# A change to a kernel

A Trainium2 kernel in raw Bass. Each change is traced through the code before it is run; then its result is given, and at the end why.

## The inputs

From the reference program:

~~~python
D_MODEL = 1024
BATCH = 1
SEQ = 2048
DEPTH = 2
GRID_W = 64
CTX_LEN = 256
N_MIXERS = 2
N_A = (DEPTH + 1) // 2
N_B = DEPTH // 2
N_HEADS = 8
NOPE_DIM = 128
ROPE_DIM = 64
V_DIM = 128
Q_LORA = 384
KV_LORA = 256
ATTN_W = N_HEADS * V_DIM
MLA_IN = Q_LORA + KV_LORA + ROPE_DIM + ATTN_W
ROPE_BASE = 10000.0
Q_BLOCK = 128
CONV_W = D_MODEL
CONV_K = 31
CONV_PAD = CONV_K // 2
EPS = 1e-6
kernel_name = "hybrid_mla_conformer_prefix_dit"
_drawn_inputs = setup_inputs
def setup_inputs(seed: int = 0) -> dict:
    key = jax.random.key(seed)
    ks = iter(jax.random.split(key, 32))
    f32 = jnp.float32
    def nrm(shape, scale):
        return jax.random.normal(next(ks), shape, f32) * scale
    d = D_MODEL
    return {
        "x": nrm((BATCH, SEQ, d), 1.0),
        "c": nrm((BATCH, d), 1.0),
        "ctx": nrm((BATCH, CTX_LEN, d), 1.0),
        "c_ctx": nrm((d,), 1.0),
        "w_mod": nrm((DEPTH, d, 3 * d), 0.3 * d ** -0.5),
        "b_mod": nrm((DEPTH, 3 * d), 0.01),
        "g_pre": 1.0 + nrm((DEPTH, d), 0.02),
        "g_post": 1.0 + nrm((DEPTH, d), 0.02),
        "mla_w_in": nrm((N_A, d, MLA_IN), d ** -0.5),
        "mla_g_q": 1.0 + nrm((N_A, Q_LORA), 0.02),
        "mla_w_uq": nrm((N_A, Q_LORA, N_HEADS * (NOPE_DIM + ROPE_DIM)), Q_LORA ** -0.5),
        "mla_g_kv": 1.0 + nrm((N_A, KV_LORA), 0.02),
        "mla_w_ukv": nrm((N_A, KV_LORA, N_HEADS * (NOPE_DIM + V_DIM)), KV_LORA ** -0.5),
        "mla_w_o": nrm((N_A, ATTN_W, d), ATTN_W ** -0.5),
        "cv_w_in": nrm((N_B, d, 3 * CONV_W), d ** -0.5),
        "cv_w_dw": nrm((N_B, CONV_K, 1, CONV_W), CONV_K ** -0.5),
        "cv_b_dw": nrm((N_B, CONV_W), 0.01),
        "cv_g_ln": 1.0 + nrm((N_B, CONV_W), 0.02),
        "cv_b_ln": nrm((N_B, CONV_W), 0.01),
        "cv_w_o": nrm((N_B, CONV_W, d), CONV_W ** -0.5),
    }
def setup_inputs(seed=0):
    import zlib
    import numpy as np
    out = dict(_drawn_inputs(seed))
    spreads = {}
    factors = {'ctx': 5.01,
     'c_ctx': 3.106,
     'b_mod': 3.262,
     'g_pre': 8.0,
     'g_post': 8.0,
     'mla_g_q': 8.0,
     'mla_g_kv': 8.0,
     'cv_b_dw': 46.778,
     'cv_g_ln': 35.909,
     'cv_b_ln': 64.0}
    for name, (base, spread) in spreads.items():
        noise = np.random.default_rng([zlib.crc32(name.encode()), seed]).standard_normal(out[name].shape)
        drawn = base * np.exp(spread * noise) if base else spread * noise
        out[name] = __import__('jax').numpy.asarray(drawn.astype(out[name].dtype))
    for name, factor in factors.items():
        out[name] = (out[name] * factor).astype(out[name].dtype)
    return out
~~~

## The kernel

This version passes the check below. Parts that the changes do not touch are left out, as marked.

~~~python
import itertools
from contextlib import ExitStack
import numpy as np
import concourse.bass as bass
from concourse import mybir
F32 = mybir.dt.float32
F32R = mybir.dt.float32r
ALU = mybir.AluOpType
ACT = mybir.ActivationFunctionType
AXX = mybir.AxisListType.X
P = 128
D = 1024
KD = D // P
SEQ, CTX = 2048, 256
TOK = SEQ + CTX
BLK = 512
NBLK = SEQ // BLK
HEADS, NOPE, ROPE, VDIM = 8, 128, 64, 128
QL, KVL = 384, 256
KQ, KKV = QL // P, KVL // P
CONV_K, PAD = 31, 15
PHASES = 8
CCH = P // PHASES
NCOL = SEQ // PHASES
# ... lines 25 to 28 left out
NKT = TOK // P
# ... lines 30 to 54 left out
def placed(nc, name, shape, dtype, at):
    with ExitStack() as st:
        if at:
            st.enter_context(nc.sbuf_tensor("to_" + name, [P, at // 4], F32))
        return st.enter_context(nc.sbuf_tensor(name, shape, dtype))
# ... lines 60 to 112 left out
def root_mean(nc, net, out, sums, n):
    return nc.scalar.activation(out, sums, ACT.Sqrt, scale=1.0 / n, bias=net.eps[:])
def split3(nc, out, whi, wlo, xhi, xlo, first, last):
    nc.tensor.matmul(out, whi, xhi, start=first, stop=False)
    nc.tensor.matmul(out, whi, xlo, start=False, stop=False)
    return nc.tensor.matmul(out, wlo, xhi, start=False, stop=last)
def scale_rows(nc, net, l, streams):
    scale = 3 * KD * l + KD
# ... lines 121 to 132 left out
def front(nc, net):
    R = BLK // P
# ... lines 135 to 165 left out
    with nc.cleanup_on_exit(), ExitStack() as st:
# ... lines 167 to 170 left out
        whi, wlo = sb("whi", [P, 3, D], F32R), sb("wlo", [P, 3, D], F32R)
        lat = sb("lat", [P, MR * D])
        rs = sb("rs", [P, 2, BLK])
# ... lines 174 to 194 left out
        ps = st.enter_context(nc.psum_tensor("fr_ps", [P, 4, BLK], F32))
        T = st.enter_context(nc.psum_tensor("fr_T", [P, 2, BLK], F32))
# ... lines 197 to 225 left out
        def parts(which):
            return {"kv": (KQ, KKV, BLK), "q": (0, KQ, BLK), "c": (KQ, KKV, CTX)}[which]
# ... lines 228 to 320 left out
        def _(pe):
            def transposes(b, k):
# ... lines 323 to 329 left out
                for r in range(tiles):
                    mm = nc.tensor.transpose(T[:, n % 2, r * P:(r + 1) * P], xt[:, r, k * P:(k + 1) * P], net.ident[:])
# ... lines 332 to 343 left out
            for g, (t, name) in enumerate(seq):
# ... lines 345 to 348 left out
                for o, (kind, i, e, w, ctx) in enumerate(outs[g], first_out[g]):
# ... lines 350 to 354 left out
                    if kind in ("R", "G", "C"):
                        hb = 0 if ctx else hs
                        for k in range(KD):
# ... lines 358 to 365 left out
                            mm = split3(nc, out, whi[:, ws, c], wlo[:, ws, c], hhi[hb][:, k, 0:w], hlo[hb][:, k, 0:w],
                                        k == 0, k == KD - 1)
                    elif kind == "val":
                        n = slice(i * P, (i + 1) * P)
                        for k in range(KKV):
                            c = slice(k * BLK, (k + 1) * BLK)
                            a, b = (chi[:, k, n], clo[:, k, n]) if ctx else (xhi[:, KV0 + k, n], xlo[:, KV0 + k, n])
                            mm = split3(nc, out, a, b, whi[:, ws, c], wlo[:, ws, c], k == 0, k == KKV - 1)
                    else:
                        kc, x0 = (KKV, KV0) if kind == "key" else (KQ, 0)
                        for k in range(kc):
                            c = slice((e * kc + k) * P, (e * kc + k + 1) * P)
                            a, b = (chi[:, k], clo[:, k]) if ctx else (xhi[:, x0 + k], xlo[:, x0 + k])
                            mm = split3(nc, out, whi[:, ws, c], wlo[:, ws, c], a, b, k == 0, k == kc - 1)
# ... lines 380 to 393 left out
        def _(act):
# ... lines 395 to 414 left out
            def modulated(b, k):
# ... lines 416 to 422 left out
                nc.scalar.activation(tmp[:, n % 2, 0:tiles * P], T[:, n % 2, 0:tiles * P], ACT.Identity,
                                     scale=amul[:, 0, k, s:s + 1], bias=mod[:, k, s:s + 1]).then_inc(s_h, 1)
# ... lines 425 to 534 left out
        def normalise(eng, r):
            return eng.tensor_scalar(xt[:, r], xt[:, r], rx[:, r:r + 1], None, ALU.mult)
        @block.vector
        def _(dve):
            def inverse(b):
                dve.wait_ge(s_rt, b + 1)
                r = rx[:, 0:hid[b][2]]
                nc.vector.reciprocal(r, r).then_inc(s_rx, 1)
                if b:
                    dve.wait_ge(s_rx, b + 1)
                    for r in by_vector(b):
                        normalise(nc.vector, r).then_inc(s_xv, 1)
# ... lines 547 to 694 left out
def attention(nc, net):
# ... lines 696 to 701 left out
    with nc.cleanup_on_exit(), ExitStack() as st:
        sb = lambda n, s, d=F32: st.enter_context(nc.sbuf_tensor("at_" + n, s, d))
        prob = sb("prob", [P, 2, QT, TOK])
        vhi, vlo = sb("vhi", [P, NKT, VDIM], F32R), sb("vlo", [P, NKT, VDIM], F32R)
# ... lines 706 to 725 left out
        S = st.enter_context(nc.psum_tensor("at_S", [P, NCHUNK, BLK], F32))
        T = st.enter_context(nc.psum_tensor("at_T", [P, 2, BLK], F32))
# ... lines 728 to 832 left out
        def _(pe):
# ... lines 834 to 852 left out
            def transposes(h, j, n):
# ... lines 854 to 866 left out
                if kt == "den":
                    pe.wait_ge(s_dg, b * QT + QT)
                    nc.tensor.matmul(out, ones[:], dghi[:, j % 2], start=True, stop=False)
                    mm = nc.tensor.matmul(out, ones[:], dglo[:, j % 2], start=False, stop=True)
                else:
                    if kt % (BLK // P) == 0:
                        pe.wait_ge(s_exp, b * (QT * NCHUNK) + ((QT - 1) * NCHUNK + kt // (BLK // P) + 1))
                    for i in range(QT):
                        mm = nc.tensor.transpose(out[:, i * P:(i + 1) * P], prob[:, j % 2, i, kt * P:(kt + 1) * P],
# ... lines 876 to 920 left out
            def step(h, j, n):
# ... lines 922 to 943 left out
        def _(act):
# ... lines 945 to 976 left out
            def high(h, j, n):
                b = index(h, j)
                act.wait_ge(s_tr, h * (SLOTS * NBH) + (n + SLOTS * j + 1))
                kt = slots[n]
                if kt == "den":
                    if not (isinstance(b, int) and b == 0):
                        act.wait_ge(s_gden, b)
                    dst = den[:]
                else:
                    if not (isinstance(b, int) and b == 0 and kt < 3):
                        act.wait_ge(s_mm, b * NKT + (kt - 2))
                    dst = pthi[:, kt % 3]
                nc.scalar.activation(dst, T[:, (n + SLOTS * j) % 2], ACT.Copy).then_inc(s_hi, 1)
                if isinstance(b, int) and b == HEADS * NBH - 1:
                    if n == min(W_HIGH):
                        act.wait_ge(s_tr, b * SLOTS)
                    if n in W_HIGH:
                        w_o0_high(nc, net, act, W_HIGH[n])
                    if n == O_HIGH:
                        heads_high(nc, net, act, 0)
# ... lines 997 to 1048 left out
        def _(dve):
# ... lines 1050 to 1079 left out
            def denominator(h, j, i):
# ... lines 1081 to 1091 left out
                nc.vector.tensor_scalar(dghi[:, j % 2, i * P:(i + 1) * P], net.ident[:], rl[:, i % 2:i % 2 + 1], None,
                                        ALU.mult).then_inc(s_dghi, 1)
            def low(h, j, n):
                kt = slots[n]
                if kt != "den":
                    dve.wait_ge(s_hi, h * (SLOTS * NBH) + (n + SLOTS * j + 1))
                    nc.vector.tensor_tensor(ptlo[:, kt % 3], T[:, (n + SLOTS * j) % 2], pthi[:, kt % 3].bitcast(F32),
                                            ALU.subtract).then_inc(s_lo, 1)
# ... lines 1100 to 1104 left out
            def output(h, j):
# ... lines 1106 to 1110 left out
                nc.vector.tensor_tensor(og[:, j % 2], O[:], gden[:], ALU.mult).then_inc(s_og, 1)
# ... lines 1112 to 1170 left out
            for l in range(2):
                gate = 3 * KD * l + 2 * KD
                nc.vector.tensor_tensor(gp[:, l * KD:(l + 1) * KD], net.mod[:, gate:gate + KD, 0], net.gpost[:, l],
                                        ALU.mult).then_inc(s_gp, 1)
# ... lines 1175 to 1178 left out
        def _(pool):
            def gate(h, j):
# ... lines 1181 to 1185 left out
                nc.gpsimd.tensor_tensor(gden[:], den[:], gst[:, j % 2], ALU.mult).then_inc(s_gden, 1)
# ... lines 1187 to 1196 left out
            def diagonal_low(h, j, i):
# ... lines 1198 to 1201 left out
                nc.gpsimd.tensor_tensor(dgx[:], net.ident[:], rl[:, i % 2:i % 2 + 1].to_broadcast([P, P]),
                                        ALU.mult).then_inc(s_dgx, 1)
                pool.wait_ge(s_dgx, t + 1)
                nc.gpsimd.tensor_tensor(dglo[:, j % 2, i * P:(i + 1) * P], dgx[:],
                                        dghi[:, j % 2, i * P:(i + 1) * P].bitcast(F32), ALU.subtract).then_inc(s_dg, 1)
# ... lines 1207 to 1225 left out
def attn_out(nc, net):
    W = 256
    TB = W // P
    NT = SEQ // P
    R = BLK // P
    W_HIGH, W_LOW = 7, 4
    with nc.cleanup_on_exit(), ExitStack() as st:
        sb = lambda n, s, at: placed(nc, "ao_" + n, s, F32, at)
        whi, wlo, ohi, olo = net.w0hi, net.w0lo, net.o_hi, net.o_lo
# ... lines 1235 to 1240 left out
        ps = st.enter_context(nc.psum_tensor("ao_ps", [P, 3, D], F32))
        T = st.enter_context(nc.psum_tensor("ao_T", [P, 2, BLK], F32))
        s_x, s_st, s_hst = net.sems("ao_x_in", 4), net.sems("ao_stored", 2), net.sems("ao_h_stored", 4)
        s_wlo, s_olo = net.s_w0lo, net.s_olo
        (s_gp, s_y, s_ss, s_rt, s_rs, s_tmp, s_x1, s_sx, s_rtx, s_rx, s_xn, s_T, s_h,
         s_Tl) = (net.sem("ao_" + n) for n in (
             "gp", "y", "ss", "rt", "rs", "tmp", "x1", "sx", "rtx", "rx", "xn", "T", "h",
# ... lines 1248 to 1250 left out
        L = NBLK - 1
        HK = KD // 2
        EARLY = HK + 1
# ... lines 1254 to 1260 left out
        def _(sp):
# ... lines 1262 to 1269 left out
            sp.dma_start(gp[:], net.gp_flat[0:1, :].to_broadcast([P, D])).then_inc(s_gp, 16)
            for n in range(4):
                load_x(n)
            for n in range(NT):
                if n % TB == 0 and n and n // TB + 1 < NT // TB:
                    p = n // TB + 1
                    sp.wait_ge(s_y, n)
                    j = p * W // BLK
# ... lines 1278 to 1282 left out
                for spot in ((n - 1, 1), (n, 0)):
                    t, ks = turned(*spot)
                    for k in ks:
# ... lines 1286 to 1295 left out
        def _(act):
            def stat(n):
                act.wait_ge(s_y, n + 1)
                if n:
                    act.wait_ge(s_sx, n)
                nc.scalar.activation(junk[:], ps[:, n % 3], ACT.Square, accum_out=ss[:, n:n + 1]).then_inc(s_ss, 1)
                act.wait_ge(s_ss, n + 1)
                root_mean(nc, net, rr[:, n:n + 1], ss[:, n:n + 1], D).then_inc(s_rt, 1)
            def stat_x1(n):
# ... lines 1305 to 1308 left out
                root_mean(nc, net, rx[:, n:n + 1], sx[:, n:n + 1], D).then_inc(s_rtx, 1)
            def modulated(t, k):
# ... lines 1311 to 1316 left out
                nc.scalar.activation(to, T[:, n % 2, 0:w], ACT.Identity, scale=amul[:, 1, k, 0:1],
# ... lines 1318 to 1321 left out
            for n in range(NT):
                if n % TB and n // TB and n // TB + 1 < NT // TB:
                    heads_high(nc, net, act, n // TB + 1)
                t, ks = turned(n, 0)
                for k in ks:
                    modulated(t, k)
                stat(n)
                t, ks = turned(n, 1) if n + 1 < NT else (L, range(EARLY))
                for k in ks:
# ... lines 1331 to 1335 left out
            for k in range(HK):
                nc.scalar.activation(hlast[:, k, BLK - P:BLK], ps[:, 1, k * P:(k + 1) * P], ACT.Identity,
                                     scale=amul[:, 1, k, 0:1], bias=mod[:, 3 * KD + k, 0:1])
        @block.vector
        def _(dve):
            def residual(n):
                dve.wait_ge(s_rt, n + 1)
                nc.vector.reciprocal(rr[:, n:n + 1], rr[:, n:n + 1]).then_inc(s_rs, 1)
                dve.wait_ge(s_rs, n + 1)
                nc.vector.scalar_tensor_tensor(out=tmp[:], in0=ps[:, n % 3], scalar=rr[:, n:n + 1], in1=gp[:],
                                               op0=ALU.mult, op1=ALU.mult).then_inc(s_tmp, 1)
# ... lines 1347 to 1351 left out
            def normalise(n):
                dve.wait_ge(s_rtx, n + 1)
                nc.vector.reciprocal(rx[:, n:n + 1], rx[:, n:n + 1]).then_inc(s_rx, 1)
                dve.wait_ge(s_rx, n + 1)
                if n >= 2 * R:
                    dve.wait_ge(s_T, (n // R - 1) * KD)
                nc.vector.tensor_scalar(xn[:, n % (2 * R)], ob[:, n % 2], rx[:, n:n + 1], None, ALU.mult).then_inc(s_xn, 1)
# ... lines 1359 to 1362 left out
            for n in range(NT):
# ... lines 1364 to 1366 left out
                normalise(n)
            dve.wait_ge(s_Tl, 2)
            for k in range(HK, KD):
                nc.vector.tensor_scalar(hlast[:, k, BLK - P:BLK], ps[:, 1, k * P:(k + 1) * P], amul[:, 1, k, 0:1],
                                        mod[:, 3 * KD + k, 0:1], ALU.mult, ALU.add)
        @block.tensor
        def _(pe):
            def transposes(t, k):
# ... lines 1375 to 1378 left out
                for r in range(width(t) // P):
                    mm = nc.tensor.transpose(T[:, n % 2, r * P:(r + 1) * P],
                                             xn[:, t % 2 * R + r, k * P:(k + 1) * P], net.ident[:])
                mm.then_inc(s_T, 1)
            for n in range(NT):
# ... lines 1384 to 1386 left out
                p, tok = n // TB % 2, slice((n % TB) * P, (n % TB + 1) * P)
                for h in range(2):
                    c = slice(h * BLK, (h + 1) * BLK)
                    for k in range(KD):
                        if n == 0 and h == 0:
                            pe.wait_ge(s_wlo, k + 1)
                        mm = split3(nc, ps[:, n % 3, c], ohi[:, p, k, tok], olo[:, p, k, tok],
                                    whi[:, k, c], wlo[:, k, c], k == 0, k == KD - 1)
                    if h == 1:
                        mm.then_inc(s_y, 1)
                    t, ks = turned(n, h)
                    for k in ks:
# ... lines 1399 to 1402 left out
            for half in range(2):
                for k in range(half * HK, (half + 1) * HK):
                    mm = nc.tensor.transpose(ps[:, 1, k * P:(k + 1) * P], xn[:, (NT - 1) % (2 * R), k * P:(k + 1) * P],
                                             net.ident[:])
                mm.then_inc(s_Tl, 1)
def conv_in(nc, net, hhi, hlo, z0, zs, qs):
    GROUPS = D // P
    CH = P // CCH
    with nc.cleanup_on_exit(), ExitStack() as st:
# ... lines 1412 to 1415 left out
        whi, wlo = sb("whi", [P, 3, D], F32R), sb("wlo", [P, 3, D], F32R)
# ... lines 1417 to 1428 left out
        ps = st.enter_context(nc.psum_tensor("ci_ps", [P, 8, BLK], F32))
# ... lines 1430 to 1432 left out
        (s_const, s_pad, s_taps, s_whi, s_wlo, s_ab, s_g, s_sig, s_mul, s_thi, s_tlo, s_uhi, s_ulo, s_bhi, s_blo, s_cv,
         s_z, s_zero, s_z0, s_d, s_zs, s_dsq, s_qs) = (net.sem("ci_" + n) for n in (
             "const", "pad", "taps", "whi", "wlo", "ab", "g", "sig", "mul", "thi", "tlo", "uhi", "ulo", "bhi", "blo",
# ... lines 1436 to 1449 left out
        def banded(t):
            return (t.rearrange("p (j f) -> p j f", j=OFFS).unsqueeze(2).to_broadcast([P, OFFS, CCH, PHASES]),
                    mask[:].unsqueeze(1).unsqueeze(3).to_broadcast([P, OFFS, CCH, PHASES]))
# ... lines 1453 to 1471 left out
        def _(sp):
            for b in range(NBLK - 1):
                for half in range(2):
                    k = slice(half * KD // 2, (half + 1) * KD // 2)
# ... lines 1476 to 1490 left out
            def store_z(g, q):
                sp.wait_ge(s_z, g * CH + (q + 1))
                sp.dma_start(net.z_chunks[bass.ds(g * CH + q, 1)].rearrange("a p n -> p (a n)"),
                             zb[:, q % 2]).then_inc(s_zst[q % 2], 16)
            def body(g, first, last):
# ... lines 1496 to 1498 left out
                for n in range(CH):
# ... lines 1500 to 1503 left out
                    if not last and n < 3:
                        sp.wait_ge(s_wlo, g * 3 + (n + 1))
# ... lines 1506 to 1532 left out
        def w_high(act, g, s, first):
# ... lines 1534 to 1539 left out
            nc.scalar.activation(whi[:, s], wst[:, s], ACT.Copy).then_inc(s_whi, 1)
        @block.scalar
        def _(act):
            def h_high(n):
                if n >= KD:
                    act.wait_ge(s_h[(n - KD) // 4], 16)
                nc.scalar.activation(h_tile(hhi, n), h_tile(raw_h, n), ACT.Copy).then_inc(s_hhi, 1)
# ... lines 1547 to 1556 left out
            def u_high(g, q):
# ... lines 1558 to 1560 left out
                nc.scalar.activation(uhi[:, q % 2, HALO:HALO + NCOL], raw[:, q % 4], ACT.Copy).then_inc(s_uhi, 1)
            def evict_z(g, q):
# ... lines 1563 to 1566 left out
                nc.scalar.activation(zb[:, q % 2], ps[:, 6 + q % 2, 0:NCOL], ACT.Identity,
                                     bias=bdw[:, bass.ds(g * CH + q, 1)]).then_inc(s_z, 1)
# ... lines 1569 to 1573 left out
            def gate(g, b):
                act.wait_ge(s_g, g * 4 + (b + 1))
                sigmoid(g, NBLK + b, ps[:, (8 + b) % 6], False)
            def body(g, first, last):
# ... lines 1578 to 1582 left out
                for n in range(CH):
# ... lines 1584 to 1591 left out
                    if n % 2 == 0:
                        act.wait_ge(s_ab, g * 8 + (n + 1))
                        sigmoid(g, n // 2, ps[:, n % 6], first)
# ... lines 1595 to 1607 left out
                nc.scalar.activation(thi[:], taps[:], ACT.Copy).then_inc(s_thi, 1)
                if not last:
                    for b in range(NBLK):
                        gate(g, b)
                else:
                    gate(g, 0)
                    u_high(g, 0)
                    u_high(g, 1)
                    for x in TAIL[1:]:
# ... lines 1617 to 1620 left out
                        else:
                            gate(g, int(x[1]))
# ... lines 1623 to 1625 left out
        def _(dve):
            def w_low(g, s):
                dve.wait_ge(s_whi, g * 3 + (s + 1))
                nc.vector.tensor_tensor(wlo[:, s], wst[:, s], whi[:, s].bitcast(F32), ALU.subtract).then_inc(s_wlo, 1)
            def product(g, n, dst, src, stored):
# ... lines 1631 to 1633 left out
                nc.vector.tensor_tensor(dst.rearrange("p s n -> p n s"), src.rearrange("p (n s) -> p n s", s=PHASES),
                                        sig[:, n % 2].rearrange("p (n s) -> p n s", s=PHASES),
                                        ALU.mult).then_inc(s_mul, 1)
# ... lines 1637 to 1639 left out
            def chunk_sums(g, q):
                n = g * CH + q
                dve.wait_ge(s_z, n + 1)
# ... lines 1643 to 1649 left out
                nc.vector.tensor_tensor(d[:], zb[:, q % 2], z0[:], ALU.subtract).then_inc(s_d, 1)
                dve.wait_ge(s_d, n + 1)
                nc.vector.tensor_tensor(zs[:], zs[:], d[:], ALU.add).then_inc(s_zs, 1)
            def band_and_low(g, q):
                if not isinstance(g, int) or g or q >= 2:
                    dve.wait_ge(s_cv, g * CH + (q - 1))
                nc.vector.tensor_tensor(bhi[:, q % 2], *banded(thi[:, q].bitcast(F32)), ALU.mult).then_inc(s_bhi, 1)
                dve.wait_ge(s_uhi, g * CH + (q + 1))
                nc.vector.tensor_tensor(ulo[:, q % 2, HALO:HALO + NCOL], raw[:, q % 4],
                                        uhi[:, q % 2, HALO:HALO + NCOL].bitcast(F32), ALU.subtract).then_inc(s_ulo, 1)
            def gate(g, b):
                product(g, NBLK + b, gb[:, b % 2], ps[:, (8 + b) % 6],
                        None if isinstance(g, int) and g == 0 and b < 2 else (s_gst[b % 2], g * 32 + 16 * (b // 2)))
            def h_low(n):
                dve.wait_ge(s_hhi, n + 1)
                nc.vector.tensor_tensor(h_tile(hlo, n), h_tile(raw_h, n), h_tile(hhi, n).bitcast(F32),
                                        ALU.subtract).then_inc(s_hlo, 1)
            def body(g, first, last):
# ... lines 1668 to 1671 left out
                for n in range(CH):
# ... lines 1673 to 1680 left out
                    if n % 2:
                        dve.wait_ge(s_ab, g * 8 + (n + 1))
                        product(g, b, ub[:, b % 2], ps[:, n % 6],
# ... lines 1684 to 1694 left out
                nc.vector.tensor_tensor(tlo[:], taps[:], thi[:].bitcast(F32), ALU.subtract).then_inc(s_tlo, 1)
                if not last:
                    for b in range(NBLK):
                        gate(g, b)
                else:
                    gate(g, 0)
                    band_and_low(g, 0)
                    band_and_low(g, 1)
                    for x in TAIL[1:]:
# ... lines 1704 to 1707 left out
                        else:
                            gate(g, int(x[1]))
# ... lines 1710 to 1722 left out
        def _(pe):
            def product(g, s, bank, b):
                for k in range(KD):
                    if isinstance(g, int) and g == 0 and s == B:
                        pe.wait_ge(s_hlo, (b + 1) % NBLK * KD + k + 1)
                    mm = split3(nc, ps[:, bank], whi[:, s, k * P:(k + 1) * P], wlo[:, s, k * P:(k + 1) * P],
                                hhi[:, home(b), k], hlo[:, home(b), k], k == 0, k == KD - 1)
                return mm
            def convolve(g, q):
# ... lines 1732 to 1734 left out
                if not isinstance(g, int) or g or q >= 2:
                    pe.wait_ge(s_z, g * CH + (q - 1))
                for j in range(OFFS):
                    w = [t[:, q % 2, j].rearrange("p c f -> p (c f)") for t in (bhi, blo)]
                    mm = split3(nc, ps[:, 6 + q % 2, 0:NCOL], w[0], w[1], uhi[:, q % 2, j:j + NCOL],
                                ulo[:, q % 2, j:j + NCOL], j == 0, j == OFFS - 1)
                mm.then_inc(s_cv, 1)
            def gate(g, b):
# ... lines 1743 to 1748 left out
            def body(g, first, last):
                for b in range(NBLK):
                    for s in (B, A):
                        n = 2 * b + s
                        if b == 0:
                            pe.wait_ge(s_wlo, g * 3 + (s + 1))
# ... lines 1755 to 1767 left out
                pe.wait_ge(s_wlo, g * 3 + 3)
                if not last:
                    for b in range(NBLK):
                        gate(g, b)
                else:
                    for x in TAIL:
                        if isinstance(x, int):
                            convolve(g, x)
                        else:
                            gate(g, int(x[1]))
            loop(pe, body)
        @block.gpsimd
        def _(pool):
            def bands(g):
                pool.wait_ge(s_tlo, g + 1)
                for q in range(CH):
                    if not isinstance(g, int) or g or q >= 2:
                        pool.wait_ge(s_cv, g * CH + (q - 1))
                    nc.gpsimd.tensor_tensor(blo[:, q % 2], *banded(tlo[:, q]), ALU.mult).then_inc(s_blo, 1)
# ... lines 1787 to 1790 left out
def conv_out(nc, net, z0, zs, qs):
    W = NCOL
    TB = W // P
    NB = SEQ // W
    HK = KD // 2
    PARTS = P // PHASES
    EACH = D // PARTS
    with nc.cleanup_on_exit(), ExitStack() as st:
        sb = lambda n, s, d=F32: st.enter_context(nc.sbuf_tensor("co_" + n, s, d))
        wlo, whi = (sb(n, [P, KD, D], F32R) for n in ("wlo", "whi"))
        z, gt = sb("z", [P, 2, KD, W]), sb("gt", [P, 2, KD, W])
        vhi, vlo = sb("vhi", [P, 2, KD, W], F32R), sb("vlo", [P, 2, KD, W], F32R)
# ... lines 1803 to 1805 left out
        same, pick = sb("same", [P, CCH, PHASES]), sb("pick", [P, PHASES, P])
        m, m2, dev = sb("m", [P, W]), sb("m2", [P, W]), sb("dev", [P, W])
        mu, rs = sb("mu", [P, 2, W]), sb("rs", [P, 2, W])
        v = sb("v", [P, KD, W])
# ... lines 1810 to 1815 left out
        ps = st.enter_context(nc.psum_tensor("co_ps", [P, 2, D], F32))
        pst = st.enter_context(nc.psum_tensor("co_stat", [P, 2, BLK], F32))
        pall = st.enter_context(nc.psum_tensor("co_all", [P, BLK], F32))
        s_z, s_gt = net.sems("co_z_in", 2), net.sems("co_gt_in", 2)
        s_x, s_st = net.sems("co_x_in", 2), net.sems("co_stored", 2)
        (s_const, s_whi, s_wlo, s_same, s_m, s_all, s_dev, s_m2, s_stat, s_mu, s_rt, s_rs, s_zc, s_zn, s_v, s_vg,
         s_vhi, s_vlo, s_y, s_ss, s_mr, s_rr, s_tmp, s_out) = (net.sem("co_" + n) for n in (
             "const", "whi", "wlo", "same", "m", "all", "dev", "m2", "stat", "mu", "rt", "rs", "zc", "zn", "v",
             "vg", "vhi", "vlo", "y", "ss", "mr", "rr", "tmp", "out"))
        block = st.enter_context(nc.Block())
        def parts(b):
            n = 2 if b == 0 else HK
# ... lines 1828 to 1833 stand in the diff
                    g = slice(half * HK, (half + 1) * HK)
                    sp.dma_start(dst[:, b % 2, g], src[g, :, b].rearrange("g p n -> p g n")).then_inc(sem[b % 2], 16)
        def rows(dram, b, u):
            return dram.rearrange("(n s) d -> s n d", s=PHASES)[b, u * P:(u + 1) * P, :]
        @block.sync
        def _(sp):
            def load_x(b, u):
                sp.dma_start(xt[:, u], rows(net.x1, b, u)).then_inc(s_x[u], 16)
            load_zg(sp, 0)
            for dst, src in ((gln[:], net.g_ln), (bln[:], net.b_ln), (gp[:], net.gp_flat[1:2, :].to_broadcast([P, D]))):
# ... lines 1844 to 1847 left out
            for b in range(NB):
                if b + 2 < NB:
                    sp.wait_ge(s_vg, before(b + 1))
                    load_zg(sp, b + 2)
                for u in range(TB):
                    sp.wait_ge(s_out, b * TB + (u + 1))
                    sp.dma_start(rows(net.out, b, u), ob[:, u]).then_inc(s_st[u], 16)
                    if b + 1 < NB:
                        load_x(b + 1, u)
            for u in range(TB):
                sp.wait_ge(s_st[u], 16 * NB)
        @block.scalar
        def _(act):
            def mean_and_root(b):
# ... lines 1862 to 1869 stand in the diff
                for i, ks in enumerate(parts(b)):
                    if only not in (None, i):
                        continue
                    act.wait_ge(s_zn, before(b) + (i + 1))
                    for k in range(ks.start, ks.stop):
                        nc.scalar.activation(v[:, k], z[:, b % 2, k], ACT.Silu,
                                             scale=gln[:, k:k + 1], bias=bln[:, k:k + 1]).then_inc(s_v, 1)
            def high(b, only=None):
                if b >= 2:
                    act.wait_ge(s_y, TB * (b - 1))
                for i, k in enumerate(parts(b)):
                    if only not in (None, i):
                        continue
                    act.wait_ge(s_vg, before(b) + (i + 1))
                    nc.scalar.activation(vhi[:, b % 2, k], v[:, k], ACT.Copy).then_inc(s_vhi, 1)
            def stat(b, u):
                n = b * TB + u
                act.wait_ge(s_y, n + 1)
                if n:
                    act.wait_ge(s_ss, n)
                if n >= 2:
                    act.wait_ge(s_tmp, n - 1)
                nc.scalar.activation(junk[:], ps[:, u], ACT.Square, accum_out=ss[:, u:u + 1]).then_inc(s_ss, 1)
                act.wait_ge(s_ss, n + 1)
                root_mean(nc, net, rr[:, u:u + 1], ss[:, u:u + 1], D).then_inc(s_mr, 1)
            def weights_high(first, last):
# ... lines 1896 to 1914 stand in the diff
                if b + 1 < NB:
                    if b:
                        mean_and_root(b + 1)
                    swish(b + 1)
                    high(b + 1)
                stat(b, 0)
            stat(NB - 1, 1)
        @block.vector
        def _(dve):
            def centre(b):
                dve.wait_ge(s_mu, b + 1)
                dve.wait_ge(s_z[b % 2], 32 * (b // 2 + 1))
                for k in parts(b):
# ... lines 1928 to 1936 stand in the diff
                    nc.vector.tensor_tensor(z[:, b % 2, k], z[:, b % 2, k],
                                            rs[:, b % 2].unsqueeze(1).to_broadcast([P, k.stop - k.start, W]),
                                            ALU.mult).then_inc(s_zn, 1)
            def gate(b):
                dve.wait_ge(s_gt[b % 2], 32 * (b // 2 + 1))
                for k in parts(b):
                    dve.wait_ge(s_v, KD * b + k.stop)
                    nc.vector.tensor_tensor(v[:, k], v[:, k], gt[:, b % 2, k], ALU.mult).then_inc(s_vg, 1)
            def low(b):
                for i, k in enumerate(parts(b)):
                    dve.wait_ge(s_vhi, before(b) + (i + 1))
                    nc.vector.tensor_tensor(vlo[:, b % 2, k], v[:, k], vhi[:, b % 2, k].bitcast(F32),
                                            ALU.subtract).then_inc(s_vlo, 1)
            def residual(b, u):
# ... lines 1951 to 1954 left out
                nc.vector.scalar_tensor_tensor(out=tmp[:], in0=ps[:, u], scalar=rr[:, u:u + 1], in1=gp[:],
                                               op0=ALU.mult, op1=ALU.mult).then_inc(s_tmp, 1)
                dve.wait_ge(s_tmp, n + 1)
                dve.wait_ge(s_x[u], 16 * (b + 1))
                if b:
                    dve.wait_ge(s_st[u], 16 * b)
                nc.vector.tensor_tensor(ob[:, u], tmp[:], xt[:, u], ALU.add).then_inc(s_out, 1)
            def weights_low(first, last):
                for k in range(first, last):
# ... lines 1964 to 1981 stand in the diff
            nc.vector.tensor_tensor(dev[:], zs[:], zs[:], ALU.mult).then_inc(s_dev, 1)
            dve.wait_ge(s_dev, 1)
# ... lines 1984 to 1990 stand in the diff
                                           op1=ALU.add).then_inc(s_dev, 1)
            dve.wait_ge(s_dev, 2)
            nc.vector.tensor_tensor(dev[:], dev[:], dev[:], ALU.mult).then_inc(s_dev, 1)
# ... lines 1994 to 2004 stand in the diff
                    normalise(b + 1)
                if b:
                    residual(b - 1, 1)
                if b + 1 < NB:
                    gate(b + 1)
                    low(b + 1)
                residual(b, 0)
            residual(NB - 1, 1)
# ... lines 2013 to 2022 stand in the diff
                             stop=True).then_inc(s_all, 1)
            pe.wait_ge(s_same, 2)
# ... lines 2025 to 2033 stand in the diff
                    for h in range(2):
                        c = slice(h * BLK, (h + 1) * BLK)
                        for k in range(KD):
                            if u == 0 and h == 0:
# ... lines 2038 to 2045 stand in the diff
                            statistics(b + 2)
                    mm.then_inc(s_y, 1)
def build(nc, io, out):
    with ExitStack() as stack:
        net = Net(nc, stack)
        sb = lambda n, s, d=F32: stack.enter_context(nc.sbuf_tensor(n, s, d))
        scratch = lambda n, s: nc.dram_tensor(n, s, F32, kind="Internal").ap()
        net.x, net.ctx, net.c_cols, net.out = io["x"], io["ctx"], io["c_cols"], out
        net.w_mod, net.b_mod, net.g_pre, net.g_post = io["w_mod"], io["b_mod"], io["g_pre"], io["g_post"]
        net.c_rows, net.w_modr, net.w_front, net.g_q, net.g_kv = (
            io[n] for n in ("c_rows", "w_modr", "w_front", "g_q", "g_kv"))
        net.w_o0, net.cv_w_in, net.taps, net.b_dw = io["w_o0"], io["cv_w_in"], io["taps"], io["b_dw"]
        net.g_ln, net.b_ln, net.w_o1 = io["g_ln"], io["b_ln"], io["w_o1"]
        net.ident_in, net.mask_in, net.phase_in, net.rope_tab = (io[n] for n in ("ident", "mask", "phase", "rope_tab"))
        net.gate0 = scratch("silu_gate0", [HEADS, P, SEQ])
        net.qn = scratch("q_nope", [HEADS, P, SEQ])
        net.qr = scratch("q_rope", [HEADS // 2, P, SEQ])
        net.qr_heads = net.qr.rearrange("t (e p) n -> (t e) p n", e=2)
        net.kn = scratch("k_nope", [HEADS, P, TOK])
        net.kr = scratch("k_rope", [P, TOK])
        net.v = scratch("values", [NKT, P, HEADS * VDIM])
        net.og = scratch("attn_gated", [HEADS, P, SEQ])
        net.x1 = scratch("x1", [SEQ, D])
        net.h1 = scratch("h1", [KD, P, SEQ])
        net.u_phases = scratch("u_phases", [KD, P, PHASES, NCOL])
        net.u_chunks = net.u_phases.rearrange("g (q c) s n -> (g q) (c s) n", c=CCH)
        net.z_phases = scratch("z_phases", [KD, P, PHASES, NCOL])
        net.z_chunks = net.z_phases.rearrange("g (q c) s n -> (g q) (c s) n", c=CCH)
        net.gate1 = scratch("silu_gate1", [KD, P, PHASES, NCOL])
        net.gp_row = scratch("gate_rows", [2 * KD, P])
        net.gp_flat = net.gp_row.rearrange("(l k) p -> l (k p)", l=2)
        net.ident, net.ones = sb("ident", [P, P]), sb("ones", [P, P])
        net.eps = sb("eps", [P, 1])
        net.phase = sb("phase", [P, PHASES])
        net.s_wo1 = net.sems("w_o1_in", KD)
        net.s_cw = net.sems("cv_w_in", 3)
        net.s_w0, net.s_o = net.sems("w_o0_in", KD), net.sems("og_in", 2)
        net.s_w0hi, net.s_w0lo, net.s_ohi, net.s_olo = (net.sem(n) for n in ("w_o0_high", "w_o0_low", "og_high", "og_low"))
        net.s_st = net.sems("fr_stored", 4)
        net.s_q = net.sems("q_in", 2)
        net.s_k1, net.s_krin, net.s_krhi, net.s_kr, net.s_khi, net.s_klo, net.s_qhi, net.s_qlo = (net.sem(n) for n in (
            "first_k_in", "kr_in", "kr_high", "kr_low", "k_high", "k_low", "q_high", "q_low"))
        net.s_ogst, net.s_rowst = net.sems("og_stored", 2), net.sem("rows_stored")
        net.mod = sb("mod", [P, 6 * KD, 2])
        net.amul = sb("amul", [P, 2, KD, 2])
        net.cc = sb("c_silu", [P, KD, 2])
        net.bm = sb("b_mod", [P, MOD_TILES])
        net.gpre, net.gpost = sb("g_pre", [P, 2, KD]), sb("g_post", [P, 2, KD])
        held = NBLK * KD * BLK * 4
        net.w0hi, net.w0lo, net.w0raw = (placed(nc, n, [P, KD, D], d, at) for n, d, at in (
            ("w_o0_hi", F32R, 0), ("w_o0_lo", F32R, 92160), ("w_o0_raw", F32, 92160)))
        net.o_hi, net.o_lo, net.o_raw = (placed(nc, n, [P, 2, KD, NCOL], d, at) for n, d, at in (
            ("og_hi", F32R, 129024), ("og_lo", F32R, 145408), ("og_raw", F32, 145408)))
        net.khi, net.klo, net.krhi, net.krlo = (placed(nc, n, [P, TOK], F32R, FIRST_HOME + 4 * TOK * i)
                                                for i, n in enumerate(("at_khi", "at_klo", "at_krhi", "at_krlo")))
        net.mod_raw = placed(nc, "w_mod_raw", [P, KD, D], F32, 0)
        net.k_raw, net.kr_raw = (placed(nc, n, [P, TOK], F32, FIRST_HOME + 4 * TOK * i)
                                 for i, n in ((1, "k_raw"), (3, "kr_raw")))
        net.qst, net.qrst, net.qhi, net.qlo, net.qr_hl = (
            placed(nc, n, [P, 2, BLK], d, FIRST_HOME + 16 * TOK + 8 * BLK * i) for i, (n, d) in enumerate((
                ("at_qst", F32), ("at_qrst", F32), ("at_qhi", F32R), ("at_qlo", F32R), ("at_qr", F32R))))
        net.h1raw = placed(nc, "h1raw", [P, NBLK, KD, BLK], F32, 0)
        net.cw = placed(nc, "cv_w", [P, 3, D], F32, CW_HOME)
        net.w1raw = placed(nc, "w_o1_raw", [P, KD, D], F32, 0)
# ... lines 2110 to 2117 left out
def constants():
# ... lines 2119 to 2125 left out
    for a in range(2):
        for h in range(2):
            rows = slice(a * half + h * half // 2, a * half + (h + 1) * half // 2)
# ... lines 2129 to 2185 left out
~~~

## The check

Each version is built for the chip and then run in the instruction-level simulator with its race detector on. The run must end, and the outputs must be finite and agree with the reference within bounds. A version can fail by a data race, a semaphore race, a deadlock, NaN or inf, wrong values, a read of memory that it has not written, or a refusal by the build. The simulator fills memory that was never written with NaN and refuses most reads of bytes that still belong to an earlier tile.

## Change 1, to the kernel above

~~~diff
--- before.py
+++ after.py
@@ -1828,6 +1828,8 @@
             return [slice(k, k + n) for k in range(0, KD, n)]
         def before(b):
             return sum(len(parts(x)) for x in range(b))
+        def stat_cols(b):
+            return slice(b % 2 * W, (b % 2 + 1) * W)
         def load_zg(sp, b):
             for dst, src, sem in ((z, net.z_phases, s_z), (gt, net.gate1, s_gt)):
                 for half in range(2):
@@ -1862,8 +1864,8 @@
                 act.wait_ge(s_stat, 2 * (b + 1))
                 if b >= 2:
                     act.wait_ge(s_zn, before(b - 1))
-                nc.scalar.activation(mu[:, b % 2], pst[:, 0, 0:W], ACT.Copy, scale=1.0 / PARTS).then_inc(s_mu, 1)
-                root_mean(nc, net, rs[:, b % 2], pst[:, 1, 0:W], D).then_inc(s_rt, 1)
+                nc.scalar.activation(mu[:, b % 2], pst[:, 0, stat_cols(b)], ACT.Copy, scale=1.0 / PARTS).then_inc(s_mu, 1)
+                root_mean(nc, net, rs[:, b % 2], pst[:, 1, stat_cols(b)], D).then_inc(s_rt, 1)
             def swish(b, only=None):
                 if b:
                     act.wait_ge(s_vlo, before(b))
@@ -1896,19 +1898,24 @@
                 for k in range(first, last):
                     act.wait_ge(net.s_wo1[k], 16)
                     nc.scalar.activation(whi[:, k], wst[:, k], ACT.Copy).then_inc(s_whi, 1)
-            weights_high(0, 5)
+            weights_high(0, 3)
             nc.scalar.activation(warm[:, 0:1], net.eps[:], ACT.Sqrt)
             mean_and_root(0)
+            mean_and_root(1)
             nc.scalar.activation(warm[:, 1:2], net.eps[:], ACT.Silu)
             act.wait_ge(s_const, 48)
-            for i in range(len(parts(0)) + 1):
-                if i < len(parts(0)):
-                    swish(0, i)
-                if i:
-                    high(0, i - 1)
-                    if i < KD - 4:
-                        weights_high(4 + i, 5 + i)
-            mean_and_root(1)
+            swish(0, 0)
+            high(0, 0)
+            swish(0, 1)
+            weights_high(3, 4)
+            high(0, 1)
+            swish(0, 2)
+            weights_high(4, 5)
+            swish(0, 3)
+            high(0, 2)
+            weights_high(5, 6)
+            high(0, 3)
+            weights_high(6, KD)
             for b in range(NB):
                 if b:
                     stat(b - 1, 1)
@@ -1928,9 +1935,11 @@
                     nc.vector.tensor_tensor(z[:, b % 2, k], z[:, b % 2, k],
                                             mu[:, b % 2].unsqueeze(1).to_broadcast([P, k.stop - k.start, W]),
                                             ALU.subtract).then_inc(s_zc, 1)
-            def normalise(b):
+            def inverse(b):
                 dve.wait_ge(s_rt, b + 1)
                 nc.vector.reciprocal(rs[:, b % 2], rs[:, b % 2]).then_inc(s_rs, 1)
+            def normalise(b):
+                inverse(b)
                 dve.wait_ge(s_rs, b + 1)
                 for i, k in enumerate(parts(b)):
                     dve.wait_ge(s_zc, before(b) + (i + 1))
@@ -1964,18 +1973,26 @@
                     dve.wait_ge(s_whi, k + 1)
                     nc.vector.tensor_tensor(wlo[:, k], wst[:, k], whi[:, k].bitcast(F32),
                                             ALU.subtract).then_inc(s_wlo, 1)
-            def gate_and_low_first():
-                dve.wait_ge(s_gt[0], 32)
-                ks = parts(0)
-                for i in range(len(ks) + 1):
-                    if i < len(ks):
-                        dve.wait_ge(s_v, ks[i].stop)
-                        nc.vector.tensor_tensor(v[:, ks[i]], v[:, ks[i]], gt[:, 0, ks[i]], ALU.mult).then_inc(s_vg, 1)
-                        weights_low(3 + i, 4 + i)
-                    if i:
-                        dve.wait_ge(s_vhi, i)
-                        nc.vector.tensor_tensor(vlo[:, 0, ks[i - 1]], v[:, ks[i - 1]], vhi[:, 0, ks[i - 1]].bitcast(F32),
-                                                ALU.subtract).then_inc(s_vlo, 1)
+            def first_part(step, i):
+                ks = parts(0)[i]
+                if step == "centre":
+                    dve.wait_ge(s_mu, 1)
+                    dve.wait_ge(s_z[0], 32)
+                    nc.vector.tensor_tensor(z[:, 0, ks], z[:, 0, ks], mu[:, 0].unsqueeze(1).to_broadcast([P, 2, W]),
+                                            ALU.subtract).then_inc(s_zc, 1)
+                if step == "scale":
+                    dve.wait_ge(s_rs, 1)
+                    dve.wait_ge(s_zc, i + 1)
+                    nc.vector.tensor_tensor(z[:, 0, ks], z[:, 0, ks], rs[:, 0].unsqueeze(1).to_broadcast([P, 2, W]),
+                                            ALU.mult).then_inc(s_zn, 1)
+                if step == "gate":
+                    dve.wait_ge(s_gt[0], 32)
+                    dve.wait_ge(s_v, ks.stop)
+                    nc.vector.tensor_tensor(v[:, ks], v[:, ks], gt[:, 0, ks], ALU.mult).then_inc(s_vg, 1)
+                if step == "low":
+                    dve.wait_ge(s_vhi, i + 1)
+                    nc.vector.tensor_tensor(vlo[:, 0, ks], v[:, ks], vhi[:, 0, ks].bitcast(F32),
+                                            ALU.subtract).then_inc(s_vlo, 1)
             nc.vector.tensor_copy(same[:], phase[:].unsqueeze(1).to_broadcast([P, CCH, PHASES])).then_inc(s_same, 1)
             nc.vector.scalar_tensor_tensor(out=m[:], in0=zs[:], scalar=1.0 / EACH, in1=z0[:], op0=ALU.mult,
                                            op1=ALU.add).then_inc(s_m, 1)
@@ -1984,7 +2001,6 @@
             nc.vector.scalar_tensor_tensor(out=m2[:], in0=dev[:], scalar=-1.0 / EACH, in1=qs[:], op0=ALU.mult,
                                            op1=ALU.add).then_inc(s_m2, 1)
             nc.vector.tensor_copy(pick[:], phase[:].unsqueeze(2).to_broadcast([P, PHASES, P])).then_inc(s_same, 1)
-            weights_low(0, 1)
             dve.wait_ge(s_all, 1)
             dve.wait_ge(s_m2, 1)
             nc.vector.scalar_tensor_tensor(out=dev[:], in0=pall[:, 0:W], scalar=-1.0 / PARTS, in1=m[:], op0=ALU.mult,
@@ -1994,11 +2010,28 @@
             dve.wait_ge(s_dev, 3)
             nc.vector.scalar_tensor_tensor(out=m2[:], in0=dev[:], scalar=float(EACH), in1=m2[:], op0=ALU.mult,
                                            op1=ALU.add).then_inc(s_m2, 1)
-            weights_low(1, 3)
-            centre(0)
-            normalise(0)
-            gate_and_low_first()
-            weights_low(KD - 1, KD)
+            weights_low(0, 2)
+            first_part("centre", 0)
+            inverse(0)
+            first_part("scale", 0)
+            first_part("centre", 1)
+            first_part("scale", 1)
+            first_part("gate", 0)
+            first_part("centre", 2)
+            first_part("scale", 2)
+            first_part("low", 0)
+            first_part("gate", 1)
+            first_part("centre", 3)
+            first_part("scale", 3)
+            first_part("low", 1)
+            weights_low(2, 3)
+            first_part("gate", 2)
+            weights_low(3, 4)
+            first_part("low", 2)
+            first_part("gate", 3)
+            weights_low(4, 5)
+            first_part("low", 3)
+            weights_low(5, KD)
             for b in range(NB):
                 if b + 1 < NB:
                     centre(b + 1)
@@ -2013,10 +2046,10 @@
         @block.tensor
         def _(pe):
             def statistics(b):
-                if b:
-                    pe.wait_ge(s_rt, b)
-                nc.tensor.matmul(pst[:, 0, 0:W], pick[:, b], m[:], start=True, stop=True).then_inc(s_stat, 1)
-                nc.tensor.matmul(pst[:, 1, 0:W], pick[:, b], m2[:], start=True, stop=True).then_inc(s_stat, 1)
+                if b >= 2:
+                    pe.wait_ge(s_rt, b - 1)
+                nc.tensor.matmul(pst[:, 0, stat_cols(b)], pick[:, b], m[:], start=True, stop=True).then_inc(s_stat, 1)
+                nc.tensor.matmul(pst[:, 1, stat_cols(b)], pick[:, b], m2[:], start=True, stop=True).then_inc(s_stat, 1)
             pe.wait_ge(s_m, 1)
             pe.wait_ge(s_same, 1)
             nc.tensor.matmul(pall[:, 0:W], same[:].rearrange("p c s -> p (c s)"), m[:], start=True,
@@ -2025,9 +2058,25 @@
             pe.wait_ge(s_m2, 2)
             statistics(0)
             statistics(1)
+            for k in range(KD):
+                if k % 2 == 0:
+                    pe.wait_ge(s_vhi, k // 2 + 1)
+                pe.wait_ge(s_wlo, k + 1)
+                for h in range(2):
+                    c = slice(h * BLK, (h + 1) * BLK)
+                    nc.tensor.matmul(ps[:, 0, c], vhi[:, 0, k, 0:P], whi[:, k, c], start=k == 0, stop=False)
+                    nc.tensor.matmul(ps[:, 0, c], vhi[:, 0, k, 0:P], wlo[:, k, c], start=False, stop=False)
+                if k % 2 == 0:
+                    pe.wait_ge(s_vlo, k // 2 + 1)
+                for h in range(2):
+                    c = slice(h * BLK, (h + 1) * BLK)
+                    mm = nc.tensor.matmul(ps[:, 0, c], vlo[:, 0, k, 0:P], whi[:, k, c], start=False, stop=k == KD - 1)
+            mm.then_inc(s_y, 1)
             for b in range(NB):
                 for u in range(TB):
                     n = b * TB + u
+                    if n == 0:
+                        continue
                     if n >= 2:
                         pe.wait_ge(s_tmp, n - 1)
                     tok = slice(u * P, (u + 1) * P)
@@ -2038,8 +2087,6 @@
                                 for i, ks in enumerate(parts(b)):
                                     if ks.start == k:
                                         pe.wait_ge(s_vlo, before(b) + (i + 1))
-                            if n == 0 and h == 0:
-                                pe.wait_ge(s_wlo, k + 1)
                             mm = split3(nc, ps[:, u, c], vhi[:, b % 2, k, tok], vlo[:, b % 2, k, tok],
                                         whi[:, k, c], wlo[:, k, c], k == 0, k == KD - 1)
                         if u == 1 and h == 0 and b + 2 < NB:
~~~

### Trace

1. The hunks, in diff order.
 - `stat_cols(b)` is new: columns 0:256 for even b, 256:512 for odd b (W = NCOL = 256).
 - `mean_and_root` now reads `pst[:, 0/1, stat_cols(b)]` instead of `0:W`.
 - The scalar prologue calls `mean_and_root(1)` right after `mean_and_root(0)` and reorders `swish`, `high` and `weights_high` (buffers v, vhi, whi; semaphores s_v, s_vhi, s_whi).
 - `normalise` is split into `inverse` and the rest (rs, s_rs).
 - `gate_and_low_first` becomes `first_part(step, i)` (z, v, vlo; s_zc, s_zn, s_vg, s_vlo).
 - `weights_low(0, 1)` moves later, and the vector prologue is a hand-written sequence.
 - `statistics(b)` waits `s_rt >= b - 1` only for b >= 2 and writes `stat_cols(b)` of `pst`.
 - PE gets a k-outer block for n = 0 on `ps[:, 0]`. The loop skips n = 0 and the old `s_wlo` wait is gone.

2. Shape of the PSUM tensor. `pst` is `[P, 2, BLK]` F32 with BLK = 512, so each middle index is 2048 bytes, one whole bank. Tensors before it: `ps` is [P, 2, 1024], four banks; with `pst` two and `pall` one, that makes seven of eight. `pst[:, 0, 0:256]` and `pst[:, 0, 256:512]` are therefore two halves of one bank, and likewise for index 1. The new columns separate bytes, not banks.

3. Does start=True of `statistics(1)` damage the values of `statistics(0)`? It clears written-bits over the bank but leaves data. Each statistics matmul is a complete group with start and stop, so nothing is later accumulated on the cleared half. The values survive; no fault of values here.

4. What orders PE's write of `statistics(1)` against ACT's read for block 0? PE issues, after `pe.wait_ge(s_m2, 2)`:
 - `statistics(0)`: bank 0 columns 0:256, s_stat = 1; bank 1 columns 0:256, s_stat = 2.
 - `statistics(1)`: b = 1, so `if b >= 2` is false and there is no wait; bank 0 columns 256:512, s_stat = 3; bank 1, s_stat = 4.
 ACT issues `act.wait_ge(s_stat, 2 * (b + 1))`, which is 2 for b = 0, then the Copy from `pst[:, 0, 0:256]`, then the Sqrt from `pst[:, 1, 0:256]` with s_rt = 1. From s_stat = 2 on, ACT may read bank 0 while PE writes the other half of bank 0 on all 128 partitions. No semaphore stands between them. Before the change, `if b: pe.wait_ge(s_rt, b)` held PE until s_rt was 1, after both ACT reads.

5. Is this pair a real overlap or only a formal one? PE goes from the second matmul to the third with no wait. ACT before this point has `weights_high(0, 3)` and one small Sqrt, while PE depends on the vector chain m, dev, m2, s_all, dev, m2. ACT can well be parked on s_stat >= 2. The third matmul streams 256 fp32 columns into bank 0 just when ACT wakes and reads 256 columns of it. The Trainium skill's PSUM page states that a TensorE write and a ScalarE read of one bank and quadrant at the same time is a PSUM_COLLISION, also for disjoint columns, and that guarding must be by bank and not by address.

6. Same question for the later blocks. `statistics(2)` is issued in n = 1 after `pe.wait_ge(s_rt, 1)`, and `mean_and_root(1)` may then still be reading columns 256:512 of the banks whose columns 0:256 PE writes. For the last, `statistics(7)` waits s_rt >= 6, which covers blocks 0 to 5, while the read for block 6 is not covered. The same-bytes hazard is closed (block b-2 is done), but the same-bank one stays open.

7. Vector against scalar prologue: can it deadlock?
 - DVE: `weights_low(0, 2)` needs whi 2; ACT's first three give it. Centre 0 needs s_mu 1; `inverse(0)` needs s_rt 1; scale 0 gives s_zn 1; centre 1 and scale 1 give s_zn 2.
 - ACT: `swish(0, 0)` needs s_zn 1 and gives s_v 2. DVE gate 0 needs s_v 2 and gives s_vg 1; ACT `high(0, 0)` gives s_vhi 1; DVE low 0 follows scale 2 (s_zn 3).
 - `swish(0, 1)` gives s_v 4; gate 1 gives s_vg 2; `weights_high(3, 4)` and `high(0, 1)` give s_vhi 2. `swish(0, 2)` needs s_zn 3. `swish(0, 3)` needs s_zn 4, which scale 3 gives before low 1.
 - `weights_low(2, 3)` needs whi 3; gate 2 needs s_v 6 and gives s_vg 3; `weights_low(3, 4)` needs whi 4; `high(0, 2)` gives s_vhi 3 for low 2; gate 3 needs s_v 8 and gives s_vg 4; `weights_low(4, 5)` needs whi 5.
 - `weights_high(5, 6)`, `high(0, 3)` give s_vhi 4 for low 3; `weights_high(6, KD)` brings whi to 8 for `weights_low(5, KD)`.
 All waits are met. Totals s_zc 4, s_zn 4, s_vg 4, s_vlo 4, s_rs 1 equal `before(1)` = 4 and the inverse count, so the steady loop starts aligned.

8. `mean_and_root(1)` earlier: it writes `mu[:, 1]` and `rs[:, 1]`, which no block-0 line touches. Its wait is s_stat >= 4, met with no ACT dependency in `statistics(1)`. It closes.

9. PE block for n = 0: k = 0 waits s_vhi 1 and s_wlo 1, k = 2 waits s_vhi 2 and s_wlo 3, k = 7 waits s_wlo 8. `s_wlo >= k + 1` also covers `whi[:, k]`, since `weights_low` waited `s_whi >= k + 1`. The `vlo` matmuls wait s_vlo k//2 + 1. `ps[:, 0, c]` is one bank per h; start is on the first matmul for k = 0 in each, and stop on the last for k = 7. The final matmul raises s_y to 1 and n = 1 raises it to 2, so `s_y >= n + 1` keeps its meaning. The removed wait for n = 0 is replaced, and n = 1 follows all eight weight waits on the same queue. DVE waits nothing from PE in its prologue after s_all, so no cycle arises.

10. Does s_stat become ambiguous now that 3 and 4 can arrive early? All increments come from PE matmuls, which complete in program order by the Trainium skill's TensorE page. So s_stat >= 2 still means `statistics(0)` is complete. No semaphore race.

11. Weighing. The prologue reorder, the counts and the k-outer product close. What does not close is the dropped `s_rt` wait: disjoint columns of one bank are used as a double buffer. The earliest meeting is PE `statistics(1)` writing bank 0 of `pst` against ACT's Copy of `pst[:, 0, 0:256]`, with no order and a probable overlap in time. The values would be right if only bytes were compared, which leaves some room for a pass. The forecast is a PSUM bank conflict between TensorE and ScalarE on `pst`.

Verdict before the run: it fails with a data race (chance of passing: 17 in 100).

### Result

The version failed with a data race.

~~~text
PsumBankConflict: PSUM bank conflict (core 0): Activation READ(co_stat) and the earlier PE WRITE(co_stat) both use PSUM bank 4, partitions 0-31, and nothing orders them: the earlier instruction is PE instruction #13950 and engine Activation is only synchronized with PE instructions through #13949.
Prior Instruction I-20184 :  PE Matmult out=[dt.float32@co_stat_set+256:[[1024, 128], [1, 256]]] in=[dt.float32@co_m_set:[[256, 128], [1, 256]], dt.float32@co_pick_set+128:[[1024, 128], [1, 128]]] start_tensor_calc=True stop_tensor_calc=True tile_size=(128, 128) tile_position=(0, 0)  update:S[co_stat]++1
Current Instruction I-19567 : ACT Activation wait:S[co_stat]>=2 out=[dt.float32@co_mu_set:[[512, 128], [1, 256]]] in=[dt.float32@co_stat_set:[[1024, 128], [1, 256]], 0, 0.0625, 0] func=ActivationFunctionType.Copy  update:S[co_mu]++1
~~~

## Trying a fix

Step 4 found this fault, and step 6 its later form: I-20184, PE #13950, writes `co_stat_set+256`; I-19567 reads columns 0:256 in bank 4 and is synchronised only through #13949. The repair must separate neighbouring blocks by bank, which `pst` already has room for.

~~~diff
--- before.py
+++ after.py
@@ -1829,6 +1829,4 @@
         def before(b):
             return sum(len(parts(x)) for x in range(b))
-        def stat_cols(b):
-            return slice(b % 2 * W, (b % 2 + 1) * W)
         def load_zg(sp, b):
             for dst, src, sem in ((z, net.z_phases, s_z), (gt, net.gate1, s_gt)):
@@ -1865,6 +1863,6 @@
                 if b >= 2:
                     act.wait_ge(s_zn, before(b - 1))
-                nc.scalar.activation(mu[:, b % 2], pst[:, 0, stat_cols(b)], ACT.Copy, scale=1.0 / PARTS).then_inc(s_mu, 1)
-                root_mean(nc, net, rs[:, b % 2], pst[:, 1, stat_cols(b)], D).then_inc(s_rt, 1)
+                nc.scalar.activation(mu[:, b % 2], pst[:, b % 2, 0:W], ACT.Copy, scale=1.0 / PARTS).then_inc(s_mu, 1)
+                root_mean(nc, net, rs[:, b % 2], pst[:, b % 2, W:2 * W], D).then_inc(s_rt, 1)
             def swish(b, only=None):
                 if b:
@@ -2049,6 +2047,6 @@
                 if b >= 2:
                     pe.wait_ge(s_rt, b - 1)
-                nc.tensor.matmul(pst[:, 0, stat_cols(b)], pick[:, b], m[:], start=True, stop=True).then_inc(s_stat, 1)
-                nc.tensor.matmul(pst[:, 1, stat_cols(b)], pick[:, b], m2[:], start=True, stop=True).then_inc(s_stat, 1)
+                nc.tensor.matmul(pst[:, b % 2, 0:W], pick[:, b], m[:], start=True, stop=True).then_inc(s_stat, 1)
+                nc.tensor.matmul(pst[:, b % 2, W:2 * W], pick[:, b], m2[:], start=True, stop=True).then_inc(s_stat, 1)
             pe.wait_ge(s_m, 1)
             pe.wait_ge(s_same, 1)
~~~

Each block now owns one bank. ACT reads it after both its matmuls, and PE returns to it two blocks later, behind `s_rt >= b - 1`, which covers both reads. The second start clears only written-bits, so the finished mean keeps its data. PSUM use and semaphore counts are unchanged. The remaining risk is a fault hidden in the reordered prologue or in the n = 0 product, whose printed waits all close. Chance of passing: 90 in 100.

The patched version passed the check.

The pass confirms that one bank per block closes the conflict; the patched version was not run on a chip. The patch cures the fault and gives up nothing of the change. Two statements of the try are wrong. "step 6 its later form": for blocks 2 to 7 other waits already put the previous block's reads first. "must separate neighbouring blocks by bank": restoring the wait on `s_rt` for `statistics(1)` would order them too.

## Why change 1 failed

The deciding rule is the one in the Trainium skill's PSUM page: guard by bank × quadrant, not by address. Before the change, `if b: pe.wait_ge(s_rt, b)` kept it. The page measures TensorE writes colliding with ScalarE reads even at disjoint columns, with wrong data read, so a chip would be harmed when these accesses overlap. This kernel's overlap on a chip is not run.

The trace in hindsight. The forecast was right. Step 4 decided it: s_stat >= 2 admits ACT while PE's third statistics matmul may be writing the other half of the bank.

Step 6 is false in both its examples. At `statistics(2)`, "`mean_and_root(1)` may then still be reading". ACT issues `high(0, 0)` after `mean_and_root(1)`, and PE's n = 0 block already waited s_vhi >= 1, so those reads are done. At `statistics(7)`, s_rt >= 6 alone does not cover block 6's read, but PE issues it in n = 11 after `pe.wait_ge(s_tmp, n - 1)`, that is s_tmp >= 10. The tenth s_tmp comes from `residual(4, 1)`, which DVE issues after `normalise(6)`, and that waited s_rt >= 7, so block 6's reads are done.

The same chain covers every `statistics(b + 2)` with b >= 1, so the same-bank hazard that step 6 leaves open for the later blocks is closed; only `statistics(1)` is unordered.

Step 5's probable overlap in time was a guess; the result settles only that no order exists. The patched version keeps the prologue and the n = 0 block and passes, which supports steps 7 and 9.

To carry over. When a change double-buffers a PSUM tile and relaxes a wait, check every pair of accesses by two different engines, reads and writes alike. The two must be ordered by semaphores, or lie in different 2 KiB banks or different 32-partition quadrants; different columns of one bank are not enough.
